# Two-layer encoder trunk with gated recurrence, windowed attention and feed-forward

A Trainium2 kernel in Tile, and a series of changes to it. Each change is traced through the code, then its result is given.

The kernel runs two encoder layers over two sequences (`NG = 2`) of 512 tokens, with the activations that feed the projections kept feature-major as pairs of F32R tiles, a high part and a residual, so that `mm3` keeps near-F32 precision from three matmuls. In each layer `hgrn` computes a bidirectional gated recurrence: `pairs` handles the diagonal and adjacent positions, `short`, `middle` and `far` the larger levels inside a 128-token chunk, and `states` the rest, while `weave` interleaves these with the projections of the next head pair. `attention` then computes windowed attention with a sink term, both branches are gated and projected, and a normalized residual and a squared-ReLU feed-forward layer with a second normalization follow. Matmuls and transposes go to PSUM tiles under the tags `mm` and `sm`, Vector and ScalarE evacuate them, and GpSimd takes SBUF elementwise work. Rotating tagged slots hold the tiles, and the framework derives the semaphore waits for the reads and writes of those tiles.

## The inputs

The reference program's inputs, by name, type and shape:

~~~text
x_prompt: float32 [1, 512, 1024]
x_sample: float32 [1, 512, 1024]
w_in: float32 [2, 1024, 5376]
att_sink: float32 [2, 8]
hgrn_lb: float32 [2, 2, 512]
hgrn_norm_g: float32 [2, 64]
w_proj_att: float32 [2, 512, 1024]
w_proj_hgrn: float32 [2, 512, 1024]
w_out: float32 [2, 1024, 1024]
ln1_g: float32 [2, 1024]
ln1_b: float32 [2, 1024]
w_ff1: float32 [2, 1024, 4096]
w_ff2: float32 [2, 4096, 1024]
ln2_g: float32 [2, 1024]
ln2_b: float32 [2, 1024]
~~~

## The kernel

This version passes the check below.

~~~python
from contextlib import ExitStack
import numpy as np
import concourse.bass as bass
import concourse.tile as tile
from concourse import mybir
from concourse._compat import with_exitstack
F32 = mybir.dt.float32
F32R = mybir.dt.float32r
U8 = mybir.dt.uint8
AF = mybir.ActivationFunctionType
ALU = mybir.AluOpType
AX = mybir.AxisListType
PSUM = bass.MemoryType.PSUM
DEPTH = 2
D = 1024
SEQ = 512
NG = 2
P = 128
KT = D // P
DFF = 4 * D
ALPHA = (2 * DEPTH) ** 0.25
LN_EPS = 1e-5
RMS_EPS = 1e-6
NEG = -1.0e30
ROPE_THETA = 500000.0
ROPE_DIM = 16
C_AQ, C_AK, C_AV = 0, 512, 640
C_HQ, C_FF, C_FB, C_HI, C_HG = 768, 1280, 1792, 2304, 2816
C_GA, C_GB = 3328, 4352
K_COS, K_SIN, K_MASK, K_ID, K_ONE, K_END = 0, 512, 1024, 1408, 1536, 1664
LEVELS = (1, 2, 4, 8, 16, 32, 64)
SHORT = LEVELS[1:5]
CHUNKS = ((0, 1, 2), (3, 2, 1))
M_END = len(SHORT) * 32
def shape_constants():
    half = ROPE_DIM // 2
    inv = np.power(
        np.float32(ROPE_THETA),
        -np.arange(0, ROPE_DIM, 2, dtype=np.float32) / np.float32(ROPE_DIM),
    ).astype(np.float32)
    ang = np.arange(SEQ, dtype=np.float32)[None, :] * inv[:, None]
    c = np.zeros((P, K_END), np.float32)
    m = np.zeros((P, M_END), np.float32)
    c[:, K_COS:K_COS + SEQ] = 1.0
    for r in range(P):
        d = r % 64
        if d < ROPE_DIM:
            c[r, K_COS:K_COS + SEQ] = np.cos(ang[d % half])
            c[r, K_SIN:K_SIN + SEQ] = np.sin(ang[d % half]) * (-1.0 if d < half else 1.0)
    q = np.arange(P)[:, None]
    j = np.arange(P)[None, :]
    c[:, K_MASK:K_MASK + P] = np.where(j >= q, 0.0, NEG)
    c[:, K_MASK + 2 * P:K_MASK + 3 * P] = np.where(j <= q, 0.0, NEG)
    c[:, K_ID:K_ID + P] = np.eye(P, dtype=np.float32)
    c[:, K_ONE:K_ONE + P] = np.where(q // 64 == j // 64, 1.0 / 64.0, 0.0)
    s = np.arange(P)[:, None]
    r = s % 32
    i = np.arange(32)[None, :]
    for n, h in enumerate(SHORT):
        m[:, n * 32:(n + 1) * 32] = (r // (2 * h) == i // (2 * h)) & (r // h != i // h)
    return c, m
@with_exitstack
def tile_encoder_trunk(
    ctx: ExitStack,
    tc: tile.TileContext,
    x_prompt, x_sample, w_in, att_sink, hgrn_lb, hgrn_norm_g, w_proj_att, w_proj_hgrn,
    w_out, ln1_g, ln1_b, w_ff1, w_ff2, ln2_g, ln2_b, cst, msk,
    y_prompt, y_sample,
):
    nc = tc.nc
    glob = ctx.enter_context(tc.tile_pool(name="glob", bufs=1))
    psum = ctx.enter_context(tc.tile_pool(name="psum", bufs=4, space=PSUM))
    dram = ctx.enter_context(tc.tile_pool(name="dram", bufs=1, space=bass.MemoryType.DRAM))
    xin = [x_prompt[0], x_sample[0]]
    yout = [y_prompt[0], y_sample[0]]
    x_res = dram.tile([NG * SEQ, D], F32, name="x_res")
    o_sp = [dram.tile([8, P, NG * SEQ], F32, name=f"o_sp{l}") for l in range(DEPTH)]
    gates = [dram.tile([2, KT, P, NG * SEQ], F32, name=f"gates{l}") for l in range(DEPTH)]
    def mm_ps():
        return psum.tile([P, 512], F32, tag="mm", name="mm")
    def sm_ps():
        return psum.tile([P, 512], F32, tag="sm", name="sm")
    def raw_tile():
        return glob.tile([P, 1024], F32, tag="raw", name="raw", bufs=3)
    def w_tile():
        return glob.tile([P, 2, 1024], F32R, tag="w", name="w", bufs=3)
    def slots(pool):
        return lambda: pool.tile([P, 2048], F32R, tag="X", name="X", bufs=8)
    ident = glob.tile([P, P], F32, name="ident")
    nc.scalar.dma_start(ident, cst[:, K_ID:K_ID + P])
    def split(hi, lo, src, eng=None, first=None):
        (first or nc.scalar.copy)(hi, src)
        (eng or nc.gpsimd).tensor_tensor(lo, src, hi.bitcast(F32), op=ALU.subtract)
    def pool_copy(dst, src):
        nc.gpsimd.tensor_scalar(dst, src, 1.0, None, op0=ALU.mult)
    def load_w(srcs, first=None, second=None):
        raw = raw_tile()
        rv = raw.rearrange("p (k n) -> p k n", n=P)
        k = 0
        for s in srcs:
            n = s.shape[0] // P
            nc.sync.dma_start(rv[:, k:k + n, :], s.rearrange("(k p) n -> p k n", p=P))
            k += n
        w = w_tile()
        split(w[:, 0, :k * P], w[:, 1, :k * P], raw[:, :k * P], second, first)
        return w.rearrange("p a (k n) -> p a k n", n=P)
    def mm3(ps, steps):
        n = len(steps)
        for i, (ah, al, bh, bl) in enumerate(steps):
            nc.tensor.matmul(ps, ah, bh, start=(i == 0), stop=False)
            nc.tensor.matmul(ps, ah, bl, start=False, stop=False)
            nc.tensor.matmul(ps, al, bh, start=False, stop=(i == n - 1))
    class Fm:
        def __init__(self, alloc):
            self.t = {
                (g, q, a): alloc().rearrange("p (k t) -> p k t", t=SEQ)
                for g in range(NG) for q in range(2) for a in range(2)
            }
        def at(self, g, k, a):
            return self.t[g, k // 4, a][:, k % 4, :]
        def put(self, j, nat):
            g, t0 = divmod(j * P, SEQ)
            for q in range(2):
                ps = sm_ps()
                for k in range(4):
                    nc.tensor.transpose(
                        ps[:, k * P:(k + 1) * P], nat[:, (4 * q + k) * P:(4 * q + k + 1) * P], ident
                    )
                pv = ps.rearrange("p (k t) -> p k t", t=P)
                hi = self.t[g, q, 0][:, :, t0:t0 + P]
                nc.scalar.copy(hi, pv)
                nc.vector.tensor_tensor(
                    self.t[g, q, 1][:, :, t0:t0 + P], pv, hi.bitcast(F32), op=ALU.subtract
                )
    def project(w, x, g, ks=range(KT)):
        ps = mm_ps()
        mm3(ps, [(w[:, 0, i], w[:, 1, i], x.at(g, k, 0), x.at(g, k, 1)) for i, k in enumerate(ks)])
        return ps
    def layer_norm(y, gb, st):
        s6 = st.tile([P, 2, nc.vector.BN_STATS_DIM], F32, tag="s6", name="s6", bufs=2)
        for n in range(2):
            nc.vector.bn_stats(s6[:, n], y[:, n * 512:(n + 1) * 512])
        mv = st.tile([P, nc.vector.BN_AGGR_DIM], F32, tag="mv", name="mv", bufs=2)
        nc.vector.bn_aggr(mv, s6)
        rs = st.tile([P, 1], F32, tag="rs", name="rs", bufs=2)
        nc.scalar.activation(out=rs, in_=mv[:, 1:2], func=AF.Sqrt, bias=LN_EPS)
        nc.vector.reciprocal(rs, rs)
        nb = st.tile([P, 1], F32, tag="nb", name="nb", bufs=2)
        nc.vector.tensor_scalar(nb, mv[:, 0:1], rs, -1.0, op0=ALU.mult, op1=ALU.mult)
        a, b = y[:, :512], y[:, 512:]
        nc.scalar.activation(out=b, in_=b, func=AF.Identity, bias=nb, scale=rs)
        nc.vector.scalar_tensor_tensor(a, a, mv[:, 0:1], gb[0][0], op0=ALU.subtract, op1=ALU.mult)
        nc.vector.tensor_tensor(b, b, gb[0][1], op=ALU.mult)
        nc.vector.scalar_tensor_tensor(a, a, rs, gb[1][0], op0=ALU.mult, op1=ALU.add)
        nc.gpsimd.tensor_tensor(b, b, gb[1][1], op=ALU.add)
    def gate_maker(l, x, pool):
        todo = [(w, m) for w in range(2) for m in range(KT)]
        def gate(n=1):
            for _ in range(n):
                if not todo:
                    return
                which, m = todo.pop(0)
                c0 = (C_GA, C_GB)[which] + m * P
                w = load_w([w_in[l][:, c0:c0 + P]])
                for g in range(NG):
                    gt = pool.tile([P, SEQ], F32, tag="gt", name="gt", bufs=2)
                    nc.scalar.activation(out=gt, in_=project(w, x, g), func=AF.Sigmoid)
                    nc.sync.dma_start(gates[l][which, m][:, g * SEQ:(g + 1) * SEQ], gt)
                    yield
        return gate
    def hgrn(l, x, gate):
        with tc.tile_pool(name=f"hg{l}", bufs=1) as hp:
            mk = hp.tile([P, M_END], U8, name="mk")
            mk_raw = raw_tile()
            nc.sync.dma_start(mk_raw[:, :M_END], msk)
            nc.vector.tensor_copy(mk, mk_raw[:, :M_END])
            ones = hp.tile([P, P], F32R, name="ones")
            nc.sync.dma_start(mk_raw[:, P * 2:P * 3], cst[:, K_ONE:K_ONE + P])
            nc.vector.tensor_copy(ones, mk_raw[:, P * 2:P * 3])
            bd = [hp.tile([P, 2, SEQ], F32, name=f"bd{g}") for g in range(NG)]
            near = [hp.tile([P, 4, 2, 32], F32, name=f"near{g}") for g in range(NG)]
            at = [hp.tile([P, 4, 2, P], F32, name=f"at{g}") for g in range(NG)]
            st = [hp.tile([P, 2, 3, P], F32, name=f"st{g}") for g in range(NG)]
            for t in bd + near + at + st:
                nc.gpsimd.memset(t, 0.0)
            def t2k(dt=F32):
                return hp.tile([P, SEQ], dt, tag="t2k", name="t2k", bufs=4)
            def pairs(r, vt):
                ox = r["ox"]
                other = t2k()
                for i in range(2):
                    nc.vector.tensor_tensor(
                        other[:, i::2], r["q"][:, i, i::2], r["k"][:, 1 - i, 1 - i::2], op=ALU.mult
                    )
                hi, lo = t2k(F32R), t2k(F32R)
                for w in (ox, other):
                    nc.scalar.copy(hi, w)
                    nc.vector.tensor_tensor(lo, w, hi.bitcast(F32), op=ALU.subtract)
                    ps = sm_ps()
                    nc.tensor.matmul(ps, ones, hi, start=True, stop=False)
                    nc.tensor.matmul(ps, ones, lo, start=False, stop=True)
                    if w is ox:
                        nc.vector.scalar_tensor_tensor(ox, ps, 64.0, vt, op0=ALU.mult, op1=ALU.mult)
                        continue
                    for i in range(2):
                        nc.vector.scalar_tensor_tensor(
                            w[:, i::2], ps[:, i::2], 64.0, vt[:, 1 - i::2], op0=ALU.mult, op1=ALU.mult
                        )
                    nc.gpsimd.tensor_tensor(ox, ox, w, op=ALU.add)
            def prep(p, u):
                for col in (C_FF, C_FB, C_HQ, C_HI, C_HG):
                    if l == 0 and p == 0 and col == C_FF:
                        w = w_first
                    else:
                        w = load_w(
                            [w_in[l][:, col + p * P:col + (p + 1) * P]],
                            *((nc.vector.tensor_copy, nc.vector) if l == 0 and p == 0 and col in (C_FB,) else ()),
                        )
                    for g in range(NG):
                        ps = project(w, x, g)
                        r = u[g]
                        if col in (C_FF, C_FB):
                            d = int(col == C_FB)
                            if not d:
                                r["f"] = hp.tile([P, 2, SEQ], F32, tag="F", name="F", bufs=2)
                                r["k"] = hp.tile([P, 2, SEQ], F32, tag="K", name="K", bufs=4)
                            f = r["f"][:, 1 - d]
                            nc.scalar.activation(out=f, in_=ps, func=AF.Sigmoid)
                            if l:
                                nc.gpsimd.tensor_scalar(
                                    f, f, oml[:, d, p:p + 1], lb[:, d, p:p + 1], op0=ALU.mult, op1=ALU.add
                                )
                            nc.gpsimd.tensor_scalar(r["k"][:, d], f, -1.0, 1.0, op0=ALU.mult, op1=ALU.add)
                        elif col == C_HQ:
                            sg = t2k()
                            nc.scalar.activation(out=sg, in_=ps, func=AF.Sigmoid)
                            q = t2k()
                            nc.vector.scalar_tensor_tensor(
                                q, ps, 0.125, sg, op0=ALU.mult, op1=ALU.mult
                            )
                            r["q"] = hp.tile([P, 2, SEQ], F32, tag="Q", name="Q", bufs=4)
                            nc.vector.tensor_tensor(
                                r["q"], q.unsqueeze(1).to_broadcast([P, 2, SEQ]), r["f"], op=ALU.mult
                            )
                            ox = r["ox"] = hp.tile([P, SEQ], F32, tag="ox", name="ox", bufs=4)
                            nc.vector.tensor_tensor(ox, r["k"][:, 0], r["k"][:, 1], op=ALU.add)
                            nc.vector.tensor_tensor(ox, ox, q, op=ALU.mult)
                        elif col == C_HI:
                            vt = t2k()
                            nc.scalar.copy(vt, ps)
                            ps = sm_ps()
                            for c in range(4):
                                s = slice(c * P, (c + 1) * P)
                                nc.tensor.transpose(ps[:, s], vt[:, s], ident)
                            v = hp.tile([P, 4, P], F32, tag="V", name="V", bufs=2)
                            nc.scalar.copy(v, ps)
                            r["v"] = v
                            pairs(r, vt)
                        else:
                            sg = t2k()
                            nc.scalar.activation(out=sg, in_=ps, func=AF.Sigmoid)
                            hg = hp.tile([P, SEQ], F32, tag="hg", name="hg", bufs=2)
                            nc.vector.tensor_tensor(hg, ps, sg, op=ALU.mult)
                            r["hg"] = hg
                        yield
            def keys(r, h):
                return bass.AP(
                    r["k"].tensor, r["k"].offset, [list(r["k"].ap[0]), [2 * h, SEQ // (2 * h)], [SEQ + h, 2], [1, h]]
                )
            def queries(r, h):
                return bass.AP(
                    r["q"].tensor, r["q"].offset, [list(r["q"].ap[0]), [2 * h, SEQ // (2 * h)], [SEQ + h, 2], [1, h]]
                )
            def spread(g, src):
                for e in range(2):
                    hs = slice(64 * e, 64 * e + 64)
                    dst = bd[g][hs, e, :]
                    if len(src.shape) == 4:
                        dst = dst.rearrange("p (n x h) -> p n x h", x=2, h=src.shape[3])
                    if e:
                        nc.vector.tensor_copy(dst, src[hs])
                    else:
                        nc.scalar.copy(dst, src[hs])
            def quads(g, lhs, swap):
                ps = sm_ps()
                for c in range(4):
                    for i in range(4):
                        o = c * P + 32 * (i ^ swap)
                        nc.tensor.matmul(
                            ps[32 * i:32 * i + 32, c * 64:(c + 1) * 64].rearrange("p (e t) -> p e t", e=2),
                            lhs(c, i), bd[g][:, :, o:o + 32], start=True, stop=True,
                            tile_position=(0, 32 * i),
                        )
                return ps
            def keep(g, ps, n):
                nc.vector.copy_predicated(
                    near[g].rearrange("p c e t -> p (c e) t"),
                    mk[:, n * 32:(n + 1) * 32].unsqueeze(1).to_broadcast([P, 8, 32]),
                    ps[:, :256].rearrange("p (c t) -> p c t", t=32),
                )
            def short(g, r, n, h):
                spread(g, queries(r, h))
                kx = hp.tile([P, SEQ], F32, tag="kx", name="kx", bufs=2)
                nc.scalar.copy(kx.rearrange("p (n x h) -> p n x h", x=2, h=h), keys(r, h))
                ps = quads(g, lambda c, i: kx[:, c * P + 32 * i:c * P + 32 * i + 32], 0)
                keep(g, ps, n)
            def middle(g, r):
                spread(g, queries(r, 32))
                ps = quads(
                    g, lambda c, i: r["k"][:, i % 2, c * P + 32 * i:c * P + 32 * i + 32], 1
                )
                A, N = at[g], near[g]
                for i in range(4):
                    hs = slice(32 * i, 32 * i + 32)
                    o = 32 * (i ^ 1)
                    eng = nc.scalar.copy if i % 2 else nc.vector.tensor_copy
                    eng(
                        A[hs, :, :, o:o + 32].rearrange("p c e t -> p (c e) t"),
                        ps[hs, :256].rearrange("p (c t) -> p c t", t=32),
                    )
                    nc.vector.tensor_copy(A[hs, :, :, hs], N[hs])
            def far(g, r):
                spread(g, queries(r, 64))
                ps = sm_ps()
                for c in range(4):
                    for d in range(2):
                        hs = slice(64 * d, 64 * d + 64)
                        o = c * P + 64 * (1 - d)
                        nc.tensor.matmul(
                            ps[hs, c * P:(c + 1) * P].rearrange("p (e t) -> p e t", e=2),
                            r["k"][:, d, c * P + 64 * d:c * P + 64 * d + 64],
                            bd[g][:, :, o:o + 64], start=True, stop=True,
                        )
                for d in range(2):
                    hs = slice(64 * d, 64 * d + 64)
                    nc.scalar.copy(
                        at[g][hs, :, :, 64 - 64 * d:128 - 64 * d].rearrange("p c e t -> p (c e) t"),
                        ps[hs].rearrange("p (c t) -> p c t", t=64),
                    )
            def grow(r, h):
                nb = SEQ // (2 * h)
                t = r["f"]
                qx = queries(r, h)
                tq = bass.AP(
                    t.tensor, t.offset + 1, [list(t.ap[0]), [2, nb], [2 * nb - 1, 2], [0, h]]
                )
                nc.vector.tensor_tensor(qx, qx, tq, op=ALU.mult)
                tv = t.rearrange("p d (n two) -> p d n two", two=2)
                for d in range(2):
                    kv = r["k"][:, d].rearrange("p (n two h) -> p n two h", two=2, h=h)[:, :, d]
                    nc.vector.tensor_tensor(
                        kv, kv, tv[:, 1 - d, :, 1 - d].unsqueeze(2).to_broadcast([P, nb, h]), op=ALU.mult
                    )
                odd = LEVELS.index(h) % 2
                nt = hp.tile([P, 512 >> odd], F32, tag=f"tot{odd}", name="tot", bufs=2)
                nt = nt[:, :2 * nb].rearrange("p (d n) -> p d n", d=2)
                nc.vector.tensor_tensor(nt, tv[:, :, :, 0], tv[:, :, :, 1], op=ALU.mult)
                r["f"] = nt
            def turn(g, d, r):
                ps = sm_ps()
                for i, c in enumerate(CHUNKS[d]):
                    nc.tensor.transpose(
                        ps[:, i * P:(i + 1) * P], r["k"][:, d, c * P:(c + 1) * P], ident
                    )
                kn = hp.tile([P, 3, P], F32, tag="kn", name="kn", bufs=2)
                (nc.vector.tensor_copy if d else nc.scalar.copy)(kn, ps[:, :3 * P])
                return kn
            def states(g, d, r, kn):
                S, v = st[g], r["v"]
                ps = sm_ps()
                for i, c in enumerate(CHUNKS[d]):
                    for e in range(2):
                        hs = slice(64 * e, 64 * e + 64)
                        nc.tensor.matmul(
                            ps[hs, i * 64:(i + 1) * 64], kn[:, i, hs], v[:, c, hs], start=True, stop=True
                        )
                for i, c in enumerate(CHUNKS[d]):
                    for e in range(2):
                        hs = slice(64 * e, 64 * e + 64)
                        dst = S[hs, d, i, hs]
                        src = ps[hs, i * 64:(i + 1) * 64]
                        if i == 0:
                            nc.vector.tensor_copy(dst, src)
                        else:
                            nc.vector.scalar_tensor_tensor(
                                dst, S[hs, d, i - 1, hs], r["f"][hs, 1 - d, c:c + 1], src,
                                op0=ALU.mult, op1=ALU.add,
                            )
            def finish(g, r):
                A, S, v = at[g], st[g], r["v"]
                po = sm_ps()
                for c in range(4):
                    s = slice(c * P, (c + 1) * P)
                    near_mm = [
                        (po[64 * e:64 * e + 64, s], v[:, c, 64 * e:64 * e + 64], A[:, c, e]) for e in range(2)
                    ]
                    state_mm = [
                        (po[:, s], S[:, d, i], r["q"][:, 1 - d, s])
                        for d, i in ((0, c - 1), (1, 2 - c)) if i >= 0
                    ]
                    for first, second in ((near_mm, state_mm),) if c % 2 == 0 else ((state_mm, near_mm),):
                        whole = len(first) if first is near_mm else 1
                        for i, (out, lhs, rhs) in enumerate(first):
                            nc.tensor.matmul(out, lhs, rhs, start=(i < whole), stop=False)
                        whole = len(second) if second is near_mm else 1
                        for i, (out, lhs, rhs) in enumerate(second):
                            nc.tensor.matmul(out, lhs, rhs, start=False, stop=(i >= len(second) - whole))
                o = r["ox"]
                nc.vector.tensor_tensor(o, po, o, op=ALU.add)
                sq = t2k()
                nc.scalar.activation(out=sq, in_=o, func=AF.Square)
                parts = [t2k(F32R) for _ in range(2)]
                nc.scalar.copy(parts[0], sq)
                nc.vector.tensor_tensor(parts[1], sq, parts[0].bitcast(F32), op=ALU.subtract)
                nc.vector.scalar_tensor_tensor(
                    o, o, normg[:, l:l + 1], r["hg"], op0=ALU.mult, op1=ALU.mult
                )
                r["o"], r["sq"] = o, parts
            def norm(p, u):
                rstd = []
                for r in u:
                    pm = sm_ps()
                    for a in range(2):
                        nc.tensor.matmul(pm, ones, r["sq"][a], start=(a == 0), stop=(a == 1))
                    rstd.append(t2k())
                    nc.scalar.activation(out=rstd[-1], in_=pm, func=AF.Ln, bias=RMS_EPS)
                for g, r in enumerate(u):
                    nc.scalar.activation(out=rstd[g], in_=rstd[g], func=AF.Exp, scale=-0.5)
                    nc.vector.tensor_tensor(r["o"], r["o"], rstd[g], op=ALU.mult)
                    nc.sync.dma_start(o_sp[l][4 + p][:, g * SEQ:(g + 1) * SEQ], r["o"])
            def units(p, u, prev):
                for g in range(NG):
                    grow(u[g], 1)
                if prev:
                    norm(p - 1, prev)
                yield
                for n, h in enumerate(LEVELS[1:]):
                    for g in range(NG):
                        if h < 32:
                            short(g, u[g], n, h)
                        elif h == 32:
                            middle(g, u[g])
                        else:
                            far(g, u[g])
                        grow(u[g], h)
                    yield
                kn = None
                for g in range(NG):
                    for d in range(2):
                        nxt = turn(g, d, u[g])
                        if kn is not None:
                            states(*kn)
                        kn = (g, d, u[g], nxt)
                states(*kn)
                yield
                for g in range(NG):
                    finish(g, u[g])
                yield
            def blank():
                return [dict() for _ in range(NG)]
            u = blank()
            for _ in prep(0, u):
                pass
            prev = None
            for p in range(4):
                nu = blank()
                weave(units(p, u, prev), prep(p + 1, nu) if p < 3 else gate(5))
                prev, u = u, nu
            norm(3, prev)
    def weave(main, fill):
        for _ in main:
            next(fill, None)
        for _ in fill:
            pass
    def attention(l, x, gate):
        with tc.tile_pool(name=f"at{l}", bufs=1) as ap:
            tab = ap.tile([P, K_ID], F32, name="tab")
            nc.sync.dma_start(tab, cst[:, :K_ID])
            cos, sin = tab[:, K_COS:K_COS + SEQ], tab[:, K_SIN:K_SIN + SEQ]
            mask = tab[:, K_MASK:K_MASK + 3 * P]
            part = [ap.tile([P, SEQ], F32, name=f"part{i}") for i in range(2)]
            for t in part:
                nc.gpsimd.memset(t, 0.0)
            next_part = [0]
            def t2k():
                return ap.tile([P, SEQ], F32, tag="t2k", name="t2k", bufs=4)
            def rope_dup(ps, scale):
                q = t2k()
                nc.scalar.activation(out=q, in_=ps, func=AF.Copy, scale=scale)
                pr = part[next_part[0]]
                next_part[0] ^= 1
                for r in range(0, P, 64):
                    nc.sync.dma_start(pr[r:r + 8], q[r + 8:r + 16])
                    nc.sync.dma_start(pr[r + 8:r + 16], q[r:r + 8])
                t = t2k()
                nc.vector.tensor_tensor(t, pr, sin, op=ALU.mult)
                nc.vector.tensor_tensor(q, q, cos, op=ALU.mult)
                dup = []
                for e in range(2):
                    hs, os = slice(64 * e, 64 * e + 64), slice(64 - 64 * e, 128 - 64 * e)
                    z = ap.tile([P, SEQ], F32, tag="dup", name="dup", bufs=6)
                    nc.vector.tensor_tensor(z[hs], q[hs], t[hs], op=ALU.add)
                    nc.sync.dma_start(z[os], z[hs])
                    dup.append(z)
                return dup
            kst, vn, qst = {}, {}, {}
            def prep_k():
                w = load_w([w_in[l][:, C_AK:C_AK + P]])
                for g in range(NG):
                    for e, z in enumerate(rope_dup(project(w, x, g), 1.0)):
                        for a in range(2):
                            kst[g, e, a] = ap.tile([P, SEQ], F32R, name=f"kst{g}{e}{a}")
                        nc.scalar.copy(kst[g, e, 0], z)
                        nc.vector.tensor_tensor(
                            kst[g, e, 1], z, kst[g, e, 0].bitcast(F32), op=ALU.subtract
                        )
            def prep_v():
                w = load_w([w_in[l][:, C_AV:C_AV + P]])
                for g in range(NG):
                    vt = t2k()
                    nc.scalar.copy(vt, project(w, x, g))
                    ps = sm_ps()
                    for c in range(4):
                        s = slice(c * P, (c + 1) * P)
                        nc.tensor.transpose(ps[:, s], vt[:, s], ident)
                    vn[g] = ap.tile([P, 4, P], F32, name=f"vn{g}")
                    nc.scalar.copy(vn[g], ps)
            def prep_q(p):
                w = load_w([w_in[l][:, C_AQ + p * P:C_AQ + (p + 1) * P]])
                for g in range(NG):
                    qst[p, g] = []
                    for e, z in enumerate(rope_dup(project(w, x, g), 0.125)):
                        t = ap.tile([P, SEQ], F32R, tag="qs", name="qs", bufs=8)
                        nc.scalar.copy(t, z)
                        os = slice(64 - 64 * e, 128 - 64 * e)
                        nc.vector.tensor_tensor(t[os], z[os], t[os].bitcast(F32), op=ALU.subtract)
                        qst[p, g].append(t)
            def span(b):
                k0, k1 = max(b - 1, 0), min(b + 2, 4)
                return k0, k1, (k1 - k0) * P
            def scores(p, g):
                kv, qs = p // 2, qst[p, g]
                m = ap.tile([P, 3, 8], F32, tag="m", name="m", bufs=2)
                den = ap.tile([P, 2, 8], F32, tag="den", name="den", bufs=2)
                sc = {}
                for e in range(2):
                    h = l * 8 + 2 * p + e
                    for b in range(4):
                        k0, k1, n = span(b)
                        i = 4 * e + b
                        ps = sm_ps()
                        for a in range(2):
                            nc.tensor.matmul(
                                ps[:, :n], qs[e][:, b * P:(b + 1) * P],
                                kst[g, kv, a][:, k0 * P:k1 * P], start=(a == 0), stop=(a == 1),
                            )
                        s = ap.tile([P, 3 * P], F32, tag="s", name="s", bufs=16)
                        mo = (k0 - b + 1) * P
                        nc.vector.tensor_tensor_reduce(
                            s[:, :n], ps[:, :n], mask[:, mo:mo + n], 1.0,
                            sink[:, h:h + 1], ALU.add, ALU.max, m[:, 0, i:i + 1],
                        )
                        sc[e, b] = s
                nc.vector.tensor_scalar(m[:, 1], m[:, 0], -1.0, None, op0=ALU.mult)
                for e in range(2):
                    h = l * 8 + 2 * p + e
                    es = slice(4 * e, 4 * e + 4)
                    nc.vector.tensor_scalar(m[:, 2, es], m[:, 1, es], sink[:, h:h + 1], None, op0=ALU.add)
                nc.scalar.activation(out=m[:, 2], in_=m[:, 2], func=AF.Exp)
                for b in range(4):
                    n = span(b)[2]
                    for e in range(2):
                        i = 4 * e + b
                        nc.scalar.activation(
                            out=sc[e, b][:, :n], in_=sc[e, b][:, :n], func=AF.Exp,
                            bias=m[:, 1, i:i + 1], accum_out=den[:, 0, i:i + 1],
                        )
                nc.vector.tensor_tensor(den[:, 0], den[:, 0], m[:, 2], op=ALU.add)
                nc.vector.reciprocal(den[:, 1], den[:, 0])
                return sc, den
            def values(p, g, sc, den):
                kv = p // 2
                po = sm_ps()
                def turn(b):
                    n = span(b)[2]
                    pts = []
                    for e in range(2):
                        i = 4 * e + b
                        s = sc[e, b]
                        nc.vector.tensor_scalar(
                            s[:, :n], s[:, :n], den[:, 1, i:i + 1], None, op0=ALU.mult
                        )
                        ps = sm_ps()
                        for c in range(0, n, P):
                            nc.tensor.transpose(ps[:, c:c + P], s[:, c:c + P], ident)
                        pt = ap.tile([P, 3 * P], F32, tag="pt", name="pt", bufs=4)
                        nc.scalar.copy(pt[:, :n], ps[:, :n])
                        pts.append(pt)
                    return pts
                def weigh(b, pts):
                    k0, k1, n = span(b)
                    for c in range(k1 - k0):
                        for e in range(2):
                            nc.tensor.matmul(
                                po[64 * e:64 * e + 64, b * P:(b + 1) * P],
                                vn[g][:, k0 + c, 64 * kv:64 * kv + 64], pts[e][:, c * P:(c + 1) * P],
                                start=(c == 0), stop=(c == k1 - k0 - 1),
                            )
                pts = turn(0)
                for b in range(4):
                    nxt = turn(b + 1) if b < 3 else None
                    weigh(b, pts)
                    pts = nxt
                o = ap.tile([P, SEQ], F32, tag="o", name="o", bufs=2)
                nc.scalar.copy(o, po)
                nc.sync.dma_start(o_sp[l][p][:, g * SEQ:(g + 1) * SEQ], o)
            fill = gate(16)
            prep_k()
            prep_q(0)
            prep_v()
            next(fill, None)
            todo = [(p, g) for p in range(4) for g in range(NG)]
            live = {}
            for i, (p, g) in enumerate(todo):
                if i == 0:
                    live[0] = scores(p, g)
                if g == 0 and p < 3:
                    prep_q(p + 1)
                if i + 1 < len(todo):
                    live[i + 1] = scores(*todo[i + 1])
                values(p, g, *live.pop(i))
            for _ in fill:
                pass
    xpool = tc.tile_pool(name="X0", bufs=1)
    a_tile = slots(xpool.__enter__())
    xT = Fm(a_tile)
    with tc.tile_pool(name="x0", bufs=1) as x0:
        xs = []
        for j in range(8):
            if j == 4:
                w_first = load_w([w_in[0][:, C_FF:C_FF + P]], pool_copy)
            t = x0.tile([P, D], F32, name=f"x0{j}")
            g, r = divmod(j, 4)
            (nc.scalar if j % 2 else nc.sync).dma_start(t, xin[g][r * P:(r + 1) * P, :])
            xs.append(t)
        for j in range(8):
            xT.put(j, xs[j])
    sink = glob.tile([P, DEPTH * 8], F32, name="sink")
    nc.sync.dma_start(
        sink, att_sink.rearrange("l h -> (l h)").unsqueeze(0).to_broadcast([P, DEPTH * 8])
    )
    normg = glob.tile([P, DEPTH], F32, name="normg")
    for h in range(2):
        nc.sync.dma_start(normg[64 * h:64 * h + 64, :], hgrn_norm_g.rearrange("l e -> e l"))
    lb = glob.tile([P, 2, 4], F32, name="lb")
    oml = glob.tile([P, 2, 4], F32, name="oml")
    def lower_bounds():
        lbraw = raw_tile()[:, :DEPTH * 8].rearrange("p (l d q) -> p l d q", l=DEPTH, d=2)
        for l in range(DEPTH):
            for d in range(2):
                nc.sync.dma_start(lbraw[:, l, d, :], hgrn_lb[l, d].rearrange("(p q) -> q p", q=P))
        lmx = glob.tile([P, 2, 4], F32, name="lmx")
        lex = glob.tile([P, 2, 2, 4], F32, name="lex")
        nc.vector.tensor_tensor(lmx, lbraw[:, 0], lbraw[:, 1], op=ALU.max)
        for l in range(DEPTH):
            nc.vector.tensor_tensor(lex[:, l], lbraw[:, l], lmx, op=ALU.subtract)
        nc.scalar.activation(out=lex, in_=lex, func=AF.Exp)
        nc.vector.tensor_tensor(lmx, lex[:, 0], lex[:, 1], op=ALU.add)
        nc.vector.reciprocal(lmx, lmx)
        nc.vector.tensor_tensor(lb, lex[:, 1], lmx, op=ALU.mult)
        nc.vector.tensor_scalar(oml, lb, -1.0, 1.0, op0=ALU.mult, op1=ALU.add)
    def x_rows(l, j):
        g, r = divmod(j, 4)
        if l == 0:
            return xin[g][r * P:(r + 1) * P, :]
        return x_res[j * P:(j + 1) * P, :]
    for l in range(DEPTH):
        last = l == DEPTH - 1
        with tc.tile_pool(name=f"gt{l}", bufs=1) as gpool:
            gate = gate_maker(l, xT, gpool)
            hgrn(l, xT, gate)
            if not last:
                lower_bounds()
            attention(l, xT, gate)
        w_hg = [load_w([w_proj_hgrn[l][:, m * P:(m + 1) * P]]) for m in range(2)]
        oT = Fm(a_tile)
        for k in (4, 5, 6, 7, 0, 1, 2, 3):
            raw = raw_tile()
            nc.sync.dma_start(raw, o_sp[l][k])
            for g in range(NG):
                src = raw[:, g * SEQ:(g + 1) * SEQ]
                hi = oT.at(g, k, 0)
                nc.scalar.copy(hi, src)
                nc.vector.tensor_tensor(oT.at(g, k, 1), src, hi.bitcast(F32), op=ALU.subtract)
        xnext = tc.tile_pool(name=f"X{l + 1}", bufs=1, side=("right", "left")[l % 2])
        c_tile = slots(xnext.__enter__())
        with tc.tile_pool(name=f"ff{l}", bufs=1) as fp:
            def acc_tile():
                return fp.tile([P, D], F32, tag="acc", name="acc", bufs=8)
            def t512():
                return fp.tile([P, 512], F32, tag="t512", name="t512", bufs=5)
            mx = Fm(c_tile)
            branch = []
            for which, wp, ks in ((1, w_proj_hgrn, range(4, 8)), (0, w_proj_att, range(4))):
                for m_ in range(KT):
                    if which and m_ < len(w_hg):
                        w = w_hg[m_]
                    else:
                        w = load_w([wp[l][:, m_ * P:(m_ + 1) * P]])
                    if which:
                        branch.append(acc_tile())
                    for g in range(NG):
                        s = slice(g * SEQ, (g + 1) * SEQ)
                        gt = t512()
                        nc.sync.dma_start(gt, gates[l][which, m_][:, s])
                        ps = project(w, oT, g, ks)
                        b = branch[m_][:, s]
                        if which:
                            nc.vector.tensor_tensor(b, ps, gt, op=ALU.mult)
                            continue
                        nc.vector.tensor_tensor(gt, ps, gt, op=ALU.mult)
                        nc.vector.tensor_tensor(b, b, gt, op=ALU.add)
                        hi = mx.at(g, m_, 0)
                        nc.scalar.copy(hi, b)
                        nc.vector.tensor_tensor(mx.at(g, m_, 1), b, hi.bitcast(F32), op=ALU.subtract)
            def load_rows(src, eng=None, early=False):
                raw = raw_tile()
                nc.sync.dma_start(raw, src)
                t = w_tile() if early else a_tile().rearrange("p (a n) -> p a n", a=2)
                split(t[:, 0], t[:, 1], raw, eng)
                return t
            def load_ln(gain, bias):
                gb = []
                for v in (gain, bias):
                    hs = []
                    for n in range(2):
                        t = t512()
                        nc.sync.dma_start(
                            t, v[l, n * 512:(n + 1) * 512].unsqueeze(0).to_broadcast([P, 512])
                        )
                        hs.append(t)
                    gb.append(hs)
                return gb
            wo = [load_rows(w_out[l][k * P:(k + 1) * P, :], (nc.vector, nc.gpsimd)[k % 2]) for k in range(KT)]
            gb = load_ln(ln1_g, ln1_b)
            acc = []
            x1 = Fm(c_tile)
            lead = 2
            pend = {}
            def out_proj(j, n, k):
                if k == 0:
                    pend[j, n] = mm_ps()
                g, r = divmod(j, 4)
                ts = slice(r * P, (r + 1) * P)
                h = slice(n * 512, (n + 1) * 512)
                mh, ml = mx.at(g, k, 0)[:, ts], mx.at(g, k, 1)[:, ts]
                wh, wl = wo[k][:, 0, h], wo[k][:, 1, h]
                nc.tensor.matmul(pend[j, n], mh, wh, start=(k == 0), stop=False)
                nc.tensor.matmul(pend[j, n], ml, wh, start=False, stop=False)
                nc.tensor.matmul(pend[j, n], mh, wl, start=False, stop=(k == KT - 1))
            for j in range(8):
                y = acc_tile()
                nc.sync.dma_start(y, x_rows(l, j))
                if j == 0:
                    for k in range(KT):
                        for i in range(lead):
                            for n in range(2):
                                out_proj(i, n, k)
                for n in range(2):
                    h = slice(n * 512, (n + 1) * 512)
                    if j >= lead:
                        for k in range(KT):
                            out_proj(j, n, k)
                    nc.vector.scalar_tensor_tensor(
                        y[:, h], y[:, h], ALPHA, pend.pop((j, n)), op0=ALU.mult, op1=ALU.add
                    )
                layer_norm(y, gb, fp)
                acc.append(y)
                if j >= 4:
                    x1.put(j - 4, acc[j - 4])
            for j in range(8 - 4, 8):
                x1.put(j, acc[j])
            def ff1(f):
                w = load_w([w_ff1[l][:, f * P:(f + 1) * P]])
                hd = a_tile().rearrange("p (a g t) -> p a g t", a=2, g=NG)
                for g in range(NG):
                    ps = project(w, x1, g)
                    t = t512()
                    nc.scalar.activation(out=t, in_=ps, func=AF.Relu)
                    nc.vector.tensor_tensor(t, t, t, op=ALU.mult)
                    nc.scalar.copy(hd[:, 0, g], t)
                    nc.vector.tensor_tensor(
                        hd[:, 1, g], t, hd[:, 0, g].bitcast(F32), op=ALU.subtract
                    )
                return hd
            def ff2(j, fs, hid, w2, first):
                g, r = divmod(j, 4)
                ts = slice(r * P, (r + 1) * P)
                for n in range(2):
                    h = slice(n * 512, (n + 1) * 512)
                    ps = mm_ps()
                    mm3(ps, [
                        (hid[f][:, 0, g, ts], hid[f][:, 1, g, ts], w2[f][:, 0, h], w2[f][:, 1, h])
                        for f in fs
                    ])
                    nc.vector.scalar_tensor_tensor(
                        acc[j][:, h], acc[j][:, h], ALPHA if first else 1.0, ps,
                        op0=ALU.mult, op1=ALU.add,
                    )
            def load_w2(f, eng=None, early=False):
                return load_rows(w_ff2[l][f * P:(f + 1) * P, :], eng, early)
            NF = DFF // P
            hid, w2 = {}, {}
            for f in (0, 1):
                hid[f] = ff1(f)
                w2[f] = load_w2(f)
            for f0 in range(0, NF - 4, 2):
                nxt = (f0 + 2, f0 + 3)
                for f in nxt:
                    hid[f] = ff1(f)
                if f0 < NF - 6:
                    for f in nxt:
                        w2[f] = load_w2(f)
                for j in range(8):
                    ff2(j, (f0, f0 + 1), hid, w2, f0 == 0)
            fs = tuple(range(NF - 4, NF))
            for f in fs[2:]:
                hid[f] = ff1(f)
            for f in fs:
                w2[f] = load_w2(f, (nc.vector, nc.gpsimd)[f % 2], f < fs[2])
            gb = load_ln(ln2_g, ln2_b)
            if not last:
                xT = Fm(c_tile)
            def close(j):
                layer_norm(acc[j], gb, fp)
                g, r = divmod(j, 4)
                if last:
                    for n in range(2):
                        h = slice(n * 512, (n + 1) * 512)
                        (nc.sync, nc.scalar)[n].dma_start(yout[g][r * P:(r + 1) * P, h], acc[j][:, h])
                else:
                    nc.sync.dma_start(x_res[j * P:(j + 1) * P, :], acc[j])
                    xT.put(j, acc[j])
            for j in range(8):
                ff2(j, fs, hid, w2, False)
                if j >= 3:
                    close(j - 3)
            for j in range(8 - 3, 8):
                close(j)
        xpool.__exit__(None, None, None)
        xpool, a_tile = xnext, c_tile
    xpool.__exit__(None, None, None)
_INS = ['x_prompt', 'x_sample', 'w_in', 'att_sink', 'hgrn_lb', 'hgrn_norm_g', 'w_proj_att',
        'w_proj_hgrn', 'w_out', 'ln1_g', 'ln1_b', 'w_ff1', 'w_ff2', 'ln2_g', 'ln2_b']
_OUTS = [((1, 512, 1024), 'float32'), ((1, 512, 1024), 'float32')]
def kernel(**inputs):
    import numpy as _np
    import concourse.bacc as _bacc
    import concourse.tile as _tile
    from concourse import mybir as _mybir
    from concourse.bass_utils import run_bass_kernel_spmd as _run
    nc = _bacc.Bacc("TRN2", target_bir_lowering=False, num_devices=1)
    arrays, args = {}, []
    named = [(name, _np.ascontiguousarray(inputs[name])) for name in _INS]
    named += list(zip(("cst", "msk"), shape_constants()))
    for name, a in named:
        arrays[f"in_{name}_dram"] = a
        args.append(nc.dram_tensor(f"in_{name}_dram", a.shape, _mybir.dt.from_np(a.dtype), kind="ExternalInput").ap())
    for i, (shape, dtype) in enumerate(_OUTS):
        dt = _mybir.dt.from_np(_np.dtype(dtype))
        args.append(nc.dram_tensor(f"out_{i}_dram", shape, dt, kind="ExternalOutput").ap())
    with _tile.TileContext(nc) as tc:
        tile_encoder_trunk(tc, *args)
    r = _run(nc, [arrays], core_ids=[0])
    got = tuple(r.results[0][f"out_{i}_dram"] for i in range(len(_OUTS)))
    return got
~~~

## The check

Each version is built for the chip and then run in the instruction-level simulator with its race detector on. The run must end, and the outputs must be finite and agree with the reference within bounds. A version can fail by a data race (a PSUM bank conflict among them), a semaphore race, a deadlock, NaN or inf, wrong values, a read of memory that it has not written, or a refusal by the build. The simulator fills memory that was never written with NaN and refuses most reads of bytes that still belong to an earlier tile. Tile gives a tile its slot at its first write; tiles of one tag take their slots in the order in which the code first writes them, while other ready work may be reordered; a deadlock over slots is found when the kernel is built.

## Change 1, to the kernel above

~~~diff
--- before.py
+++ after.py
@@ -405,8 +405,8 @@
                         whole = len(second) if second is near_mm else 1
                         for i, (out, lhs, rhs) in enumerate(second):
                             nc.tensor.matmul(out, lhs, rhs, start=False, stop=(i >= len(second) - whole))
-                o = r["ox"]
-                nc.vector.tensor_tensor(o, po, o, op=ALU.add)
+                o = t2k()
+                nc.vector.tensor_tensor(o, po, r["ox"], op=ALU.add)
                 sq = t2k()
                 nc.scalar.activation(out=sq, in_=o, func=AF.Square)
                 parts = [t2k(F32R) for _ in range(2)]
~~~

In `finish`, the sum of `po` and `r["ox"]` goes into a new `t2k()` tile instead of back into the `ox` tile. Two things are to be checked: whether the four `t2k` slots can hold `o`, `sq` and `parts` of both groups in the order of their first writes, and whether `r["o"]` stays intact until `norm` has scaled and stored it.

`finish` first writes its `t2k` tiles in the order `o`, `sq`, `parts[0]`, `parts[1]`, once per group, and the tag has `bufs=4`. Group 0's `sq` is free after its subtract, and its `parts` are free once the matmuls of `norm` have read them. Group 0's `o` stays. Group 1 then takes three slots for `o`, `sq` and `parts[0]`, which makes four, and its `parts[1]` is the fifth.

`r["o"]` now names the `t2k` tile. `norm` scales it by `rstd[g]` and then stores it, so its contents are intact, and its slot is taken until that store.

`rstd[g]` is itself a `t2k` tile, first written after group 1's `parts[1]`. Both `o` tiles therefore wait for `parts[1]` to get a slot. Group 1's `sq` and `parts[0]` are inputs of the subtract that writes `parts[1]`, so neither is released before it runs. All four slots wait on the one instruction that waits for a slot, and the build deadlocks.

Verdict: it deadlocks.

Result: the version deadlocked.

~~~text
DeadlockException: Deadlock detected!
Tile t2k_1370 (needed by I-1372, InstTensorTensor from kernel.py::414) is waiting for a slot of tag 't2k' (without tag= or offset=, a tile's tag is its name) of pool 'hg0' (bufs=4); all of that tag's slots are held by t2k_1341, t2k_1365, t2k_1367, t2k_1369.
Tile tot_2275 (needed by I-2276, InstTensorTensor from kernel.py::357) is waiting for a slot of tag 'tot0' of pool 'hg0' (bufs=2); all of that tag's slots are held by tot_1954, tot_1972.
Tile w_2471 (needed by I-2472, InstTensorCopy from kernel.py::92) is waiting for a slot of tag 'w' (without tag= or offset=, a tile's tag is its name) of pool 'glob' (bufs=3); all of that tag's slots are held by w_1976, w_2211, w_2300.
[cut]
~~~

## Change 2, to the kernel above

~~~diff
--- before.py
+++ after.py
@@ -351,9 +351,7 @@
                     nc.vector.tensor_tensor(
                         kv, kv, tv[:, 1 - d, :, 1 - d].unsqueeze(2).to_broadcast([P, nb, h]), op=ALU.mult
                     )
-                odd = LEVELS.index(h) % 2
-                nt = hp.tile([P, 512 >> odd], F32, tag=f"tot{odd}", name="tot", bufs=2)
-                nt = nt[:, :2 * nb].rearrange("p (d n) -> p d n", d=2)
+                nt = hp.tile([P, 2, nb], F32, tag=f"tot{h}", name="tot", bufs=2)
                 nc.vector.tensor_tensor(nt, tv[:, :, :, 0], tv[:, :, :, 1], op=ALU.mult)
                 r["f"] = nt
             def turn(g, d, r):
~~~

In `grow`, each level's totals get a tile of their own shape and tag `tot{h}`, in place of slices of two alternating tags. Two things are to be checked: whether the hand-built `tq` pattern addresses the right totals in a `[P, 2, nb]` tile, and whether the seven tags at two slots each fit in SBUF beside the other open pools.

`tq` starts at `t.offset + 1` with steps 2, `2 * nb - 1` and 0. Its half 0 names element 1 + 2n, total 2n + 1 of direction 0; its half 1 names 2 * nb + 2n, total 2n of direction 1. The tile read comes from the level below, with 2 * nb totals per direction side by side, and `[P, 2, nb]` keeps that layout. The addresses are right.

Seven tags at two slots take 2 × (2048 + 1024 + 512 + 256 + 128 + 64 + 32) = 8128 bytes per partition, against 6144 for the two alternating tags. The other tiles of `hg0` add 97920, of which `K` and `Q` are 32768, so the pool needs 106048.

Beside it stand `w` 24576, `raw` 12288 and `ident` 512 in `glob`, 8 × 8192 in `X0`, and 4096 in `gt0`: 107008. The sum is 213056. The Trainium skill's page "SBUF — State Buffer" leaves about 208 KiB, about 212,800 bytes, so `hg0` does not fit even before `sink` is counted.

Verdict: the build refuses it.

Result: the version was refused by the build.

~~~text
ValueError: Not enough space for pool "hg0" with 103.5625 kb per partition, max_allocated=0 in MemoryType.SB. There was 103.09375 kb per partition left
  Pool allocated at kernel.py:172
  line 871, in kernel: tile_encoder_trunk(tc, *args)
~~~

## Change 3, to the kernel above

~~~diff
--- before.py
+++ after.py
@@ -29,9 +29,9 @@
 C_GA, C_GB = 3328, 4352
 K_COS, K_SIN, K_MASK, K_ID, K_ONE, K_END = 0, 512, 1024, 1408, 1536, 1664
 LEVELS = (1, 2, 4, 8, 16, 32, 64)
-SHORT = LEVELS[1:5]
+SHORT = LEVELS[:5]
 CHUNKS = ((0, 1, 2), (3, 2, 1))
-M_END = len(SHORT) * 32
+M_END = (1 + len(SHORT)) * 32
 def shape_constants():
     half = ROPE_DIM // 2
     inv = np.power(
@@ -56,8 +56,9 @@
     s = np.arange(P)[:, None]
     r = s % 32
     i = np.arange(32)[None, :]
+    m[:, :32] = r == i
     for n, h in enumerate(SHORT):
-        m[:, n * 32:(n + 1) * 32] = (r // (2 * h) == i // (2 * h)) & (r // h != i // h)
+        m[:, (n + 1) * 32:(n + 2) * 32] = (r // (2 * h) == i // (2 * h)) & (r // h != i // h)
     return c, m
 @with_exitstack
 def tile_encoder_trunk(
~~~

The mask table gains a diagonal block in its first 32 columns and a block for level 1, and the level masks are written one block later. Two things are to be checked: whether the `M_END` columns loaded into `mk_raw` stay clear of the columns used for `ones`, and whether the block `keep` reads at `n * 32` is the mask of the level that `short` passes.

`M_END` is now 6 × 32 = 192. `nc.sync.dma_start(mk_raw[:, :M_END], msk)` fills columns 0 to 191, and `ones` passes through `mk_raw[:, P * 2:P * 3]`, columns 256 to 383. The ranges are disjoint, and `mk` is allocated with `M_END` columns, so this place holds.

`shape_constants` puts the diagonal into block 0 and levels 1, 2, 4, 8, 16 into blocks 1 to 5. `units` runs `for n, h in enumerate(LEVELS[1:])`, so `short` receives n = 0, 1, 2, 3 with h = 2, 4, 8, 16, and `keep` reads `mk[:, n * 32:(n + 1) * 32]`. Level 2 scores go through the diagonal mask, level 4 through that of level 1, level 8 through that of level 2, level 16 through that of level 4.

In `near`, key 0 with query 8 or 16 keeps the zero of the `memset`. Diagonal and adjacent positions receive level 2 and level 4 scores beside the terms that `pairs` already put into `r["ox"]`. `middle` copies `near` into `at`, and `finish` multiplies it with `v`, so the outputs are wrong.

Verdict: it gives wrong values.

Result: the version gave wrong values.

~~~text
output 0 (1, 512, 1024): relative error 3.858e-01 (under 2e-2 is asked for); farthest at (0, 254, 648): -0.2755684554576874 for -2.4239771366119385
output 1 (1, 512, 1024): relative error 3.840e-01 (under 2e-2 is asked for); farthest at (0, 333, 689): -1.1184124946594238 for 1.08859121799469
~~~

## Change 4, to the kernel above

~~~diff
--- before.py
+++ after.py
@@ -828,10 +828,12 @@
                 hid[f] = ff1(f)
             for f in fs:
                 w2[f] = load_w2(f, (nc.vector, nc.gpsimd)[f % 2], f < fs[2])
+            for j in range(8):
+                ff2(j, fs, hid, w2, False)
             gb = load_ln(ln2_g, ln2_b)
             if not last:
                 xT = Fm(c_tile)
-            def close(j):
+            for j in range(8):
                 layer_norm(acc[j], gb, fp)
                 g, r = divmod(j, 4)
                 if last:
@@ -841,12 +843,6 @@
                 else:
                     nc.sync.dma_start(x_res[j * P:(j + 1) * P, :], acc[j])
                     xT.put(j, acc[j])
-            for j in range(8):
-                ff2(j, fs, hid, w2, False)
-                if j >= 3:
-                    close(j - 3)
-            for j in range(8 - 3, 8):
-                close(j)
         xpool.__exit__(None, None, None)
         xpool, a_tile = xnext, c_tile
     xpool.__exit__(None, None, None)
~~~

The last `ff2` pass now runs for all eight row blocks before `load_ln` and before any closing `layer_norm`, instead of interleaving with `close`. Two things are to be checked: whether the tiles of `gb` and `xT` can get their `t512` and `X` slots at the new position, and whether each `acc[j]` is complete before `layer_norm` and its store.

`ff2` allocates only `mm` tiles, so the first writes of `t512` keep their order: the `t` tiles of the last `ff1`, then the four of `load_ln`. Each `t` is done after the subtract into `hd[:, 1, g]`, and the old `gb` was last read by `layer_norm` of the first loop, so five slots cover four tiles. `xT` wants the 8 `X` slots of `c_tile` that `x1` holds. The last readers of `x1` are the `project` matmuls of `ff1(30)` and `ff1(31)`, which wait for nothing in `xT` or `gb`. The `hid` and `w2` tiles that `ff2` reads sit in `a_tile` and under tag `w`.

For each j, fourteen passes over two values of `f` and this one over four add all 32 blocks to both halves of `acc[j]`. `layer_norm(acc[j], gb, fp)` rewrites the same tile, and the store and `xT.put(j, acc[j])` read it after that. The framework orders each of these reads behind the earlier write of the tile, so every block is complete.

Verdict: it passes the check.

Result: the version passed the check.

## Change 5, to the kernel above

~~~diff
--- before.py
+++ after.py
@@ -143,16 +143,17 @@
         mv = st.tile([P, nc.vector.BN_AGGR_DIM], F32, tag="mv", name="mv", bufs=2)
         nc.vector.bn_aggr(mv, s6)
         rs = st.tile([P, 1], F32, tag="rs", name="rs", bufs=2)
-        nc.scalar.activation(out=rs, in_=mv[:, 1:2], func=AF.Sqrt, bias=LN_EPS)
+        nc.vector.tensor_scalar(rs, mv[:, 1:2], LN_EPS, None, op0=ALU.add)
+        nc.scalar.activation(out=rs, in_=rs, func=AF.Sqrt)
         nc.vector.reciprocal(rs, rs)
         nb = st.tile([P, 1], F32, tag="nb", name="nb", bufs=2)
         nc.vector.tensor_scalar(nb, mv[:, 0:1], rs, -1.0, op0=ALU.mult, op1=ALU.mult)
         a, b = y[:, :512], y[:, 512:]
         nc.scalar.activation(out=b, in_=b, func=AF.Identity, bias=nb, scale=rs)
+        nc.gpsimd.tensor_tensor(b, b, gb[0][1], op=ALU.mult)
+        nc.gpsimd.tensor_tensor(b, b, gb[1][1], op=ALU.add)
         nc.vector.scalar_tensor_tensor(a, a, mv[:, 0:1], gb[0][0], op0=ALU.subtract, op1=ALU.mult)
-        nc.vector.tensor_tensor(b, b, gb[0][1], op=ALU.mult)
         nc.vector.scalar_tensor_tensor(a, a, rs, gb[1][0], op0=ALU.mult, op1=ALU.add)
-        nc.gpsimd.tensor_tensor(b, b, gb[1][1], op=ALU.add)
     def gate_maker(l, x, pool):
         todo = [(w, m) for w in range(2) for m in range(KT)]
         def gate(n=1):
~~~

In `layer_norm`, Vector adds `LN_EPS` before the `Sqrt` activation, and the gain and bias of half `b` both run on GpSimd, ahead of half `a`'s operations. Two things are to be checked: whether `rs` holds variance plus `LN_EPS` when `Sqrt` reads it in place, and whether `b` is normalized, multiplied and shifted in that order across ScalarE and GpSimd.

`nc.vector.bn_aggr(mv, s6)` leaves the variance in `mv[:, 1:2]`. Vector writes `rs` from it plus `LN_EPS`, ScalarE reads `rs` and writes its root to the same single element per partition, and Vector takes the reciprocal. Each later step reads what the one before wrote into the tile `rs`, and the framework puts a wait on each such dependency, so `Sqrt` reads variance plus `LN_EPS`.

Half `b` is columns 512 to 1023 of `y`. `Identity` needs `nb`, which comes from `mv`, so `bn_stats` has read both halves before `b` changes. ScalarE writes rs * b + nb; the first GpSimd instruction reads that and multiplies by `gb[0][1]`; the second reads the product and adds `gb[1][1]`. Three writes of one range are each guarded against the one before. `y` and `gb` are SBUF tiles, which GpSimd can reach.

Half `a` is columns 0 to 511 and reads `mv`, `rs`, `gb[0][0]` and `gb[1][0]`, nothing of `b`, so its place after `b` leaves its values as they were.

Verdict: it passes the check.

Result: the version passed the check.
